# A change to a kernel

A Trainium2 kernel in raw Bass. Each change is traced through the code before it is run; then its result is given, and at the end why.

## The inputs

From the reference program:

~~~python
D_MODEL = 1024
BATCH = 1
SEQ = 512
DEPTH = 2
DEC_BATCH = 8
DEC_SEQ = 1
PAST_LEN = 2048
PAGE_SIZE = 128
N_A_LAYERS = DEPTH // 2
N_B_LAYERS = DEPTH - N_A_LAYERS
H_A = 4
DK_A = D_MODEL // 2 // H_A
DV_A = D_MODEL // H_A
QK_A = H_A * DK_A
VW_A = H_A * DV_A
GATE_RANK = 16
GATE_TAU = 16.0
GLA_CHUNK = 32
IN_A = 2 * QK_A + 2 * VW_A + GATE_RANK
H_B = 8
DH_B = D_MODEL // (2 * H_B)
DV_B = 2 * DH_B
KW_B = H_B * 2 * DH_B
VW_B = H_B * DV_B
Q_BLOCK = 128
N_EXPERTS = 16
N_GROUPS = 4
EXPERTS_PER_GROUP = N_EXPERTS // N_GROUPS
TOP_K = 2
D_FF_EXPERT = D_MODEL // 2
DEEPNORM_ALPHA = (2.0 * DEPTH) ** 0.25
DEEPNORM_BETA = (8.0 * DEPTH) ** -0.25
LN_EPS = 1e-5
RMS_EPS = 1e-6
NEG_BIG = -1e30
kernel_name = 'yoco_gla_diffattn_grouped_moe_step'
~~~

The reference program's inputs, by name, type and shape:

~~~text
x_prompt: float32 [1, 512, 1024]
x_sample: float32 [8, 1, 1024]
c_prompt: float32 [1, 1024]
c_sample: float32 [8, 1024]
state_gla: float32 [1, 8, 4, 128, 256]
cache_k: float32 [160, 128, 8, 128]
cache_v: float32 [160, 128, 8, 128]
page_table: int32 [8, 16]
w_ada: float32 [2, 1024, 6144]
b_ada: float32 [2, 6144]
ln_mix_g: float32 [2, 1024]
ln_mix_b: float32 [2, 1024]
ln_ffn_g: float32 [2, 1024]
ln_ffn_b: float32 [2, 1024]
w_in_a: float32 [1, 1024, 3088]
w_gate_up_a: float32 [1, 16, 512]
b_gate_a: float32 [1, 512]
gn_a: float32 [1, 256]
w_o_a: float32 [1, 1024, 1024]
w_ada_kv: float32 [1024, 2048]
b_ada_kv: float32 [2048]
w_kv: float32 [1024, 2048]
w_q_b: float32 [1, 1024, 1024]
lam_q1: float32 [1, 64]
lam_k1: float32 [1, 64]
lam_q2: float32 [1, 64]
lam_k2: float32 [1, 64]
subln_b: float32 [1, 128]
w_o_b: float32 [1, 1024, 1024]
w_router: float32 [1024, 16]
b_router: float32 [16]
w_exp_gate: float32 [2, 16, 1024, 512]
w_exp_up: float32 [2, 16, 1024, 512]
w_exp_down: float32 [2, 16, 512, 1024]
~~~

## The kernel

This version passes the check below. Parts that the changes do not touch are left out, as marked.

~~~python
import math
from contextlib import ExitStack, nullcontext
import numpy as np
import concourse.bass as bass
from concourse import mybir
F32 = mybir.dt.float32
I32 = mybir.dt.int32
ALU = mybir.AluOpType
ACT = mybir.ActivationFunctionType
AX = mybir.AxisListType
P = 128
D = 1024
KT = D // P
SEQ, NS = 512, 8
TOK = SEQ + NS
TILES = [(i, P) for i in range(SEQ // P)] + [(SEQ // P, NS)]
NTT = len(TILES)
PAST, PAGE = 2048, 128
PAGES = PAST // PAGE
HA, DKA, DVA, CH = 4, 128, 256, 32
HB, DHB, DVB = 8, 64, 128
# ... lines 22 to 27 left out
SLOT_TILES = (2 * TOK + NE * (P - 1)) // P
SLOTS = SLOT_TILES * P
MORE = SLOT_TILES - NE
# ... lines 31 to 34 left out
def m_semaphore(nc, name):
    s = nc.alloc_semaphore(name=name)
    held.append(s)
    return nullcontext(s)
# ... lines 39 to 47 left out
def allocate(nc, ctx):
    m = Mem()
    def sb(name, shape, dt=F32):
        return ctx.enter_context(nc.sbuf_tensor(name, shape, dt))
    m.x = sb("x_res", [P, NTT, D])
    m.xt = sb("xt", [P, KT, SEQ + 32])
    m.M = sb("arena_m", [P, 8 * D])
    m.mod = m.M[:, 0:6 * D].rearrange("p (s v n) -> p s v n", v=3, n=D)
    m.lnr = view(m.M, 6 * D, 2, D)
    m.ident = sb("ident", [P, P])
# ... lines 58 to 68 left out
    m.ct = view(m.small, 224, KT, 32)
    m.W = sb("arena_w", [P, 24576])
    m.R = sb("arena_r", [P, 9984])
    m.ps = [ctx.enter_context(nc.psum_tensor(f"ps{i}", [P, 512], F32)) for i in range(8)]
    m.psd = lambda n: m.ps[n]
    m.modD = nc.dram_tensor("mod_rows", (NVEC, NS + 1, D), F32).ap()
    m.xmD = nc.dram_tensor("xm_rows", (TOK, D), F32).ap()
# ... lines 76 to 80 left out
def view(t, off, *shape):
    n = int(np.prod(shape))
    v = t[:, off:off + n]
    if len(shape) == 2:
        return v.rearrange("p (a b) -> p a b", b=shape[1])
    if len(shape) == 3:
        return v.rearrange("p (a b c) -> p a b c", b=shape[1], c=shape[2])
    return v
def wait(eng, sem, value):
    if not isinstance(value, int) or value > 0:
        eng.wait_ge(sem, value)
def first_chunks(nc, ctx, m, name, src):
    m.wr = [view(m.W, u * 4096, KT, 512) for u in range(2)]
    return [(m.wr[c], src.rearrange("(p k) n -> p k n", k=KT)[:, :, c * 512:(c + 1) * 512],
             ctx.enter_context(m_semaphore(nc, f"{name}_w_in{c}"))) for c in range(2)]
def stage_constants(nc, ctx, m):
    s_z = ctx.enter_context(m_semaphore(nc, "const_filled"))
    s_id = ctx.enter_context(m_semaphore(nc, "ident_ok"))
    with nc.Block() as block:
        @block.gpsimd
        def _(g):
            nc.gpsimd.memset(m.ident[:, :], 0.0).then_inc(s_z, 1)
            nc.gpsimd.memset(m.ones[:, :], 1.0)
            nc.gpsimd.memset(m.mv[:, :, :], 1.0)
            nc.gpsimd.memset(m.xt[:, :, TOK:SEQ + 32], 0.0)
            g.wait_ge(s_z, 1)
            nc.gpsimd.affine_select(out=m.ident[:, :], in_=m.ident[:, :], compare_op=ALU.not_equal, fill=1.0,
                                    base=0, pattern=[[-1, P]], channel_multiplier=1).then_inc(s_id, 1)
        @block.vector
        def _(v):
            v.wait_ge(s_id, 1)
            nc.vector.tensor_reduce(out=m.fold[:, :], in_=m.ident[:, :].rearrange("p (g r) -> p r g", r=32), axis=AX.X, op=ALU.add)
def sample_parts(nc, m, bank, lhs, w):
    for k in range(KT):
        g = k % 4
        last = nc.tensor.matmul(bank[32 * g:32 * g + 32, :], lhs[:, k, :], w[:, k, :], start=(k < 4), stop=(k >= 4),
                                tile_position=(0, 32 * g))
# ... lines 118 to 120 left out
class Ada:
    COLS = 4 * 512
    STEPS = KT // 2
    def __init__(self, nc, ctx, m, a, name, groups, bufs, bias, rows, banks):
        sem = lambda n: ctx.enter_context(m_semaphore(nc, f"{name}_ada_{n}"))
        self.nc, self.m, self.groups = nc, m, groups
        self.bufs = [view(b, 0, 2, self.COLS) for b in bufs]
        self.bias, self.rows, self.banks = bias, rows, banks
        self.w_in = [sem(f"w_in{u}") for u in range(len(bufs))]
        self.b_in, self.used, self.mm, self.ev = (sem(n) for n in ("b_in", "used", "mm", "ev"))
        self.stored = [sem(f"stored{u}") for u in range(len(rows))]
# ... lines 132 to 137 left out
    def load(self, sp, s):
        n, q, u = s // self.STEPS, s % self.STEPS, s % len(self.bufs)
        if q == 0:
            wait(sp, self.mm, n)
            sp.dma_start(self.bias, self.src[n][1].unsqueeze(0)).then_inc(self.b_in, 16)
        wait(sp, self.used, s - len(self.bufs) + 1)
        sp.dma_start(self.bufs[u], self.src[n][0][:, 2 * q:2 * q + 2, :]).then_inc(self.w_in[u], 16)
    def product(self, pe, s):
        n, q, u = s // self.STEPS, s % self.STEPS, s % len(self.bufs)
        bank = self.banks[n % len(self.banks)]
        pe.wait_ge(self.w_in[u], 16 * (s // len(self.bufs) + 1))
        if q == 0:
            wait(pe, self.ev, n - len(self.banks) + 1)
            pe.wait_ge(self.b_in, 16 * n + 16)
            for g in range(4):
                self.nc.tensor.matmul(bank[32 * g:32 * g + 32, :], self.m.ones[0:1, 0:32], self.bias[:, 512 * g:512 * g + 512],
                                      start=True, stop=False, tile_position=(0, 32 * g))
        for k in range(2):
            for g in range(4):
                last = self.nc.tensor.matmul(bank[32 * g:32 * g + 32, :], self.m.ct[:, 2 * q + k, :],
                                             self.bufs[u][:, k, 512 * g:512 * g + 512], start=False,
                                             stop=(q == self.STEPS - 1 and k == 1), tile_position=(0, 32 * g))
        last.then_inc(self.used, 1)
        if q == self.STEPS - 1:
            pe.wait_ge(self.used, s + 1)
            pe.nop().then_inc(self.mm, 1)
    def evacuate(self, eng, copy, n):
        u = n % len(self.rows)
        eng.wait_ge(self.mm, n + 1)
        wait(eng, self.stored[u], 64 * (n // len(self.rows)))
        copy(self.rows[u], self.banks[n % len(self.banks)][:, :]).then_inc(self.ev, 1)
    def store(self, eng, n):
        eng.wait_ge(self.ev, n + 1)
        for g in range(4):
            eng.dma_start(self.m.modD[self.groups[n] + g // 2, :, (g % 2) * 512:(g % 2 + 1) * 512],
                          self.rows[n % len(self.rows)][32 * g:32 * g + NS + 1, :]).then_inc(self.stored[n % len(self.rows)], 16)
    def finish(self, eng):
        for u in range(len(self.rows)):
            wait(eng, self.stored[u], 64 * ((len(self.groups) + len(self.rows) - 1 - u) // len(self.rows)))
# ... lines 177 to 194 stand in the diff
        def _(pe):
            pe.wait_ge(c_in, 32)
            for k in range(KT):
                last = nc.tensor.transpose(m.ps[0][:, k * 16:k * 16 + NS + 1],
                                           crow.rearrange("b (p k) -> b k p", k=KT)[:, k, :],
# ... lines 200 to 218 stand in the diff
def stage_modulate(nc, ctx, m, name, vec, nvec, have=0, x_in=None, keep_rows=False, ahead=()):
    sem = lambda n: ctx.enter_context(m_semaphore(nc, f"{name}_{n}"))
    mod_in, gate_in, xm_ok, tr, cp = (sem(n) for n in ("mod_in", "gate_in", "xm_ok", "transposed", "copied"))
    rows_out = [sem(f"rows_out{u}") for u in range(2)]
    xm = [m.R[:, u * D:(u + 1) * D] for u in range(2)]
    with nc.Block() as block:
        @block.sync
        def _(sp):
            if not have:
                modulation_rows(sp, m, vec, 0, 2, mod_in)
            if have < nvec == 3:
                modulation_rows(sp, m, vec, 2, 3, gate_in)
            for buf, src, loaded in ahead:
                sp.dma_start(buf, src).then_inc(loaded, 16)
            if keep_rows:
                for i, r in TILES:
                    sp.wait_ge(xm_ok, i + 1)
                    sp.dma_start(m.xmD[i * P:i * P + r, :], xm[i % 2][0:r, :]).then_inc(rows_out[i % 2], 16)
                for u in range(2):
                    sp.wait_ge(rows_out[u], 16 * ((NTT + 1 - u) // 2))
            if have < nvec == 3:
                sp.wait_ge(gate_in, 32)
        @block.vector
        def _(v):
            if not have:
                v.wait_ge(mod_in, 32)
            if x_in is not None:
                v.wait_ge(x_in, 32)
            for i, r in TILES:
                kind = i // (NTT - 1)
# ... lines 249 to 257 left out
        def _(pe):
            for i, r in TILES:
# ... lines 260 to 262 left out
                for k in range(KT):
                    last = nc.tensor.transpose(m.ps[4 * (i % 2) + k // 4][:, (k % 4) * P:(k % 4) * P + r],
                                               xm[i % 2][0:r, :].rearrange("t (p k) -> t k p", k=KT)[:, k, :],
                                               m.ident[0:r, 0:r])
                last.then_inc(tr, 1)
        @block.scalar
        def _(s):
            for i, r in TILES:
                s.wait_ge(tr, i + 1)
                for n in range(2):
                    last = nc.scalar.copy(m.xt[:, 4 * n:4 * n + 4, i * P:i * P + r],
                                          m.ps[4 * (i % 2) + n][:, :].rearrange("p (k t) -> p k t", t=P)[:, :, 0:r])
                last.then_inc(cp, 1)
def stage_gla_project(nc, ctx, m, a, ahead):
    sem = lambda n: ctx.enter_context(m_semaphore(nc, f"glap_{n}"))
# ... lines 278 to 282 left out
    m.v = view(m.W, 8192, NTT, D)
    m.r = view(m.W, 13312, NTT, D)
    m.q = view(m.W, 18432, HA, TOK)
    m.k = view(m.W, 18432 + HA * TOK, HA, TOK)
    m.g = m.R[:, 0:HA * TOK]
    m.gp, m.gs = view(m.R, 0, SEQ // P, HA, P), view(m.R, HA * SEQ, HA, NS)
    t1 = m.R[:, HA * TOK:2 * HA * TOK]
    wgd = view(m.R, 2 * HA * TOK, KT, 16)
    wgu = m.R[0:16, 2 * HA * TOK + 128:2 * HA * TOK + 640]
    gd = m.R[0:16, 2 * HA * TOK + 640:2 * HA * TOK + 640 + TOK]
    bg = m.small[:, 0:HA]
    w_src = a["w_in_a"][0].rearrange("(p k) n -> p k n", k=KT)
    ada = Ada(nc, ctx, m, a, "glap", [2, 4, 12, 6], [m.M[:, u * 4096:(u + 1) * 4096] for u in range(2)], m.R[0:1, 7680:7680 + Ada.COLS],
              [m.R[:, 6656 + 512 * u:7168 + 512 * u] for u in range(2)], [m.ps[6], m.ps[7], m.ps[2], m.ps[3]])
    with nc.Block() as block:
        @block.sync
        def _(sp):
            ada_next = {2: range(0, 5), 3: range(5, 9), 4: range(9, 13), 5: range(13, 16)}
            for c in range(1, 6):
                if c >= 2:
                    for step in ada_next[c]:
                        ada.load(sp, step)
# ... lines 305 to 315 left out
        def _(pe):
            for c in range(2):
                pe.wait_ge(w_in[c], 16)
                for h in range(HA):
# ... lines 320 to 322 left out
                    for k in range(KT):
                        w = m.wr[c][:, k, h * P:(h + 1) * P]
                        nc.tensor.matmul(m.ps[n % 2][:, :], w, m.xt[:, k, 0:SEQ], start=(k == 0), stop=(k == KT - 1))
                        last = nc.tensor.matmul(m.ps[2 + n % 2][:, 0:NS], w, m.xt[:, k, SEQ:TOK],
                                                start=(k == 0), stop=(k == KT - 1))
                    last.then_inc(qk_mm, 1)
                    ada.product(pe, n)
            pe.wait_ge(g_in, 48)
            pe.wait_ge(qk_ev, 2 * HA)
            for k in range(KT):
                nc.tensor.matmul(m.ps[0][0:16, :], wgd[:, k, :], m.xt[:, k, 0:SEQ], start=(k == 0), stop=(k == KT - 1))
                last = nc.tensor.matmul(m.ps[1][0:16, 0:NS], wgd[:, k, :], m.xt[:, k, SEQ:TOK],
# ... lines 335 to 337 left out
            for h in range(HA):
                if h >= 1:
                    pe.wait_ge(z_ev, h)
                nc.tensor.matmul(m.ps[2][:, :], wgu[:, h * P:(h + 1) * P], gd[:, 0:SEQ], start=True, stop=True)
                nc.tensor.matmul(m.ps[3][:, 0:NS], wgu[:, h * P:(h + 1) * P], gd[:, SEQ:TOK],
                                 start=True, stop=True).then_inc(z_mm, 1)
            for c in range(4):
                pe.wait_ge(w_in[c % 2], 16 * (c // 2 + 2))
                wait(pe, sh_cp, c)
                sample_parts(nc, m, m.ps[0], m.xt[:, :, SEQ:SEQ + 32], m.wr[c % 2]).then_inc(sh_mm, 1)
                for i in range(NTT - 1):
                    n = c * (NTT - 1) + i
                    wait(pe, *((v_ev, n - 3) if n - 4 < 2 * (NTT - 1) else (r_ev, n - 3 - 2 * (NTT - 1))))
                    if n == 2:
                        pe.wait_ge(ada.ev, 2)
                        pe.wait_ge(z_ev, HA)
                    for k in range(KT):
                        last = nc.tensor.matmul(m.ps[4 + n % 4][:, :], m.xt[:, k, i * P:(i + 1) * P],
                                                m.wr[c % 2][:, k, :], start=(k == 0), stop=(k == KT - 1))
                    last.then_inc(vr_mm, 1)
                    if n >= 2 and n < 10:
                        ada.product(pe, 2 * HA + n - 2)
# ... lines 360 to 363 left out
        def _(s):
            for n in range(2 * HA):
                s.wait_ge(qk_mm, n + 1)
                dst = (m.q, m.k)[n // HA]
                scale = DKA ** -0.5 if n < HA else 1.0
                nc.scalar.activation(dst[:, n % HA, 0:SEQ], m.ps[n % 2][:, :], ACT.Copy, scale=scale)
                nc.scalar.activation(dst[:, n % HA, SEQ:TOK], m.ps[2 + n % 2][:, 0:NS], ACT.Copy,
                                     scale=scale).then_inc(qk_ev, 1)
                if n == HA:
                    ada.store(s, 0)
            ada.store(s, 1)
# ... lines 375 to 377 left out
            nc.scalar.activation(t1, t1, ACT.Exp, scale=-1.0).then_inc(ex, 1)
            s.wait_ge(ex, 1)
            nc.scalar.activation(t1, t1, ACT.Ln, bias=1.0).then_inc(ln, 1)
            for c in range(4):
                s.wait_ge(sh_mm, c + 1)
                wait(s, sm_mm, c)
                nc.scalar.copy(shares, m.ps[0][:, :]).then_inc(sh_cp, 1)
# ... lines 385 to 392 left out
                if 1 <= c <= 2:
                    ada.store(s, 1 + c)
            ada.finish(s)
        @block.vector
        def _(v):
            for n in range(2):
                ada.evacuate(v, nc.vector.tensor_copy, n)
            v.wait_ge(gd_mm, 1)
            nc.vector.tensor_copy(gd[:, 0:SEQ], m.ps[0][0:16, :])
            nc.vector.tensor_copy(gd[:, SEQ:TOK], m.ps[1][0:16, 0:NS]).then_inc(gd_ev, 1)
# ... lines 403 to 406 left out
            for c in range(2):
# ... lines 408 to 411 left out
                if c == 1:
                    ada.evacuate(v, nc.vector.tensor_copy, 2)
# ... lines 414 to 419 left out
                    ada.evacuate(v, nc.vector.tensor_copy, 3)
def stage_gla_prompt(nc, ctx, m, a):
    sem = lambda n: ctx.enter_context(m_semaphore(nc, f"gla_{n}"))
    fill_ok, tab_ok, zero_ok = sem("fill_ok"), sem("tab_ok"), sem("zero_ok")
    dif_ok, exp_ok, fac_ok, kl_tr, kl_ok, at_mm, at_ok, ds_mm, s_ok, o_mm, o_ev, s_out = (
        sem(n) for n in ("dif_ok", "exp_ok", "fac_ok", "kl_tr", "kl_ok", "at_mm", "at_ok", "ds_mm", "s_ok", "o_mm",
                         "o_ev", "s_out"))
    y_fill = sem("y_fill")
    NSUB = P // CH
    NTL = SEQ // P
    off = [HA * TOK]
    def take(*shape):
        v = view(m.R, off[0], *shape)
# ... lines 433 to 438 left out
    S = [view(m.W, u * D, HA, DVA) for u in range(2)]
    QM, KM, L1, L2, QE, KL = ([view(m.W, 2 * D + (6 * u + j) * 512, HA, P) for u in range(2)] for j in range(6))
# ... lines 441 to 448 left out
    with nc.Block() as block:
# ... lines 450 to 458 left out
        def _(v):
# ... lines 460 to 480 left out
            def products(i):
# ... lines 482 to 490 left out
                for n, y in enumerate((k, q)):
                    half = halves(L2[u])[:, :, n, :]
                    V.tensor_tensor(half, halves(y)[:, :, n, :], half, ALU.mult)
# ... lines 494 to 530 left out
        def _(s):
            def exponents(i):
# ... lines 533 to 538 left out
                nc.scalar.activation(KM[u], dmid[u], ACT.Exp, scale=-1.0)
# ... lines 540 to 543 left out
            def key_rows(i):
                s.wait_ge(kl_tr, i + 1)
                wait(s, ds_mm, i - 1)
                nc.scalar.copy(kls[i % 2], kl_ps[i % 2]).then_inc(kl_ok, 1)
            def output(i):
                s.wait_ge(o_mm, i + 1)
                for n in range(2):
                    last = nc.scalar.copy(m.v[:, i, n * 512:(n + 1) * 512], m.ps[6 + n][:, :])
# ... lines 552 to 565 left out
        def _(pe):
            def factors(i):
# ... lines 568 to 570 left out
                for h in range(HA):
                    last = nc.tensor.transpose(kl_ps[u][:, h, :], KL[u][:, h, :], m.ident[:, :])
                last.then_inc(kl_tr, 1)
                wait(pe, at_ok, i - 1)
                for h in range(HA):
                    for c in range(NSUB):
                        r = slice(c * CH, (c + 1) * CH)
                        nc.tensor.matmul(at_ps[u][r, h, r], KM[u][:, h, r], QM[u][:, h, r], start=True, stop=True,
                                         tile_position=(0, c * CH))
                    for c in range(0, NSUB, 2):
                        s_, t_ = slice(c * CH, (c + 1) * CH), slice((c + 1) * CH, (c + 2) * CH)
                        nc.tensor.matmul(at_ps[u][s_, h, t_], L1[u][:, h, s_], L1[u][:, h, t_], start=True, stop=True,
                                         tile_position=(0, c * CH))
                for h in range(HA):
                    last = nc.tensor.matmul(at_ps[u][0:P // 2, h, P // 2:P], L2[u][:, h, 0:P // 2], L2[u][:, h, P // 2:P],
                                            start=True, stop=True, tile_position=(0, 0))
# ... lines 587 to 621 left out
def stage_gla_sample(nc, ctx, m, a):
    sem = lambda n: ctx.enter_context(m_semaphore(nc, f"glas_{n}"))
# ... lines 624 to 626 left out
    st = view(m.W, 0, NS * HA, DVA)
    off = HA * TOK
    eg = view(m.R, off, HA, NS)
    qsel = view(m.R, off + 32, HA, NS * NS)
# ... lines 631 to 633 left out
    with nc.Block() as block:
# ... lines 635 to 654 left out
        def _(v):
            nc.vector.memset(qsel, 0.0)
            v.drain()
            nc.vector.tensor_copy(qsel[:, :, 0:NS * NS:NS + 1], m.q[:, :, SEQ:TOK]).then_inc(qs_ok, 1)
            v.wait_ge(eg_ok, 1)
            for b in range(NS):
# ... lines 661 to 665 left out
                for h in range(HA):
                    last = nc.vector.scalar_tensor_tensor(
                        out=st[:, b * HA + h, :], in0=m.ps[2 * (b % 2) + h // 2][:, (h % 2) * DVA:(h % 2 + 1) * DVA],
                        scalar=m.k[:, h, SEQ + b:SEQ + b + 1], in1=st[:, b * HA + h, :], op0=ALU.mult, op1=ALU.add)
# ... lines 670 to 674 left out
        def _(pe):
# ... lines 676 to 685 left out
            for b in range(NS):
# ... lines 687 to 689 left out
                for h in range(HA):
                    last = nc.tensor.matmul(m.ps[4 + h][32 * h:32 * h + NS, 0:DVA], qsel[:, h, b * NS:(b + 1) * NS],
                                            st[:, b * HA + h, :], start=(b == 0), stop=(b == NS - 1),
                                            tile_position=(0, 32 * h))
            last.then_inc(o_mm, 1)
def stage_mix_output(nc, ctx, m, name, groups, gain, gate_r, factor, w_o, ln_rows, gate_vec, next_vec):
    sem = lambda n: ctx.enter_context(m_semaphore(nc, f"{name}_{n}"))
    gn_in, w_in, eps_ok, sq_ok, sd_ok, row_ok, tr, cp, mm, ev, sh_mm, sh_cp = (sem(n) for n in
        ("gn_in", "w_in", "eps_ok", "sq_ok", "sd_ok", "row_ok", "tr", "cp", "mm", "ev", "sh_mm", "sh_cp"))
# ... lines 699 to 704 left out
    w = view(m.W, 0, KT, D)
    order = [TILES[-1]] + TILES[:-1]
    ln = LayerNorm(nc, ctx, m, name)
    with nc.Block() as block:
# ... lines 709 to 723 left out
        def _(s):
            def transposed(s, n):
                i, r = order[n]
                s.wait_ge(tr, n + 1)
                for c in range(2):
                    last = nc.scalar.copy(m.xt[:, 4 * c:4 * c + 4, i * P:i * P + r],
# ... lines 730 to 732 left out
            for n, (i, r) in enumerate(order):
                s.wait_ge(sq_ok, n + 1)
                nc.scalar.activation(ss[0:r, i, :], ss[0:r, i, :], ACT.Sqrt, scale=1.0 / width, bias=m.small[0:r, 500:501]).then_inc(sd_ok, 1)
# ... lines 736 to 739 left out
                if n == 2:
                    s.wait_ge(sh_mm, 1)
                    for c in range(2):
                        last = nc.scalar.copy(shares[c], m.ps[4 + c][:, :])
# ... lines 744 to 749 left out
        def _(v):
# ... lines 751 to 779 left out
            for n, (i, r) in enumerate(order):
                v.wait_ge(mm, n + 1)
                banks = (6, 7) if n == 0 else (4, 5) if n % 2 else (6, 7)
                ln.mixed(v, i, r, [m.ps[b] for b in banks]).then_inc(ev, 1)
                ln.stats(v, i, r)
                if n:
                    ln.shift(v, *order[n - 1])
            ln.shift(v, *order[-1])
        @block.tensor
        def _(pe):
            def transpose(n):
                i, r = order[n]
                pe.wait_ge(row_ok, n + 1)
                wait(pe, cp, n - 1)
                for k in range(KT):
                    last = nc.tensor.transpose(m.ps[2 * (n % 2) + k // 4][:, (k % 4) * P:(k % 4) * P + r],
                                               m.v[0:r, i, :].rearrange("t (p k) -> t k p", k=KT)[:, k, :],
                                               m.ident[0:r, 0:r])
                last.then_inc(tr, 1)
            def project(n):
                i, r = order[n]
                pe.wait_ge(cp, n + 1)
                wait(pe, ev, n - 1)
                for c in range(2):
                    for k in range(KT):
                        last = nc.tensor.matmul(m.ps[(4 if n % 2 else 6) + c][0:r, :], m.xt[:, k, i * P:i * P + r],
# ... lines 806 to 811 left out
            for n in range(2):
                last = sample_parts(nc, m, m.ps[4 + n], m.xt[:, :, SEQ:SEQ + 32], w[:, :, n * 512:(n + 1) * 512])
# ... lines 814 to 823 left out
class LayerNorm:
    def __init__(self, nc, ctx, m, name):
        sem = lambda n: ctx.enter_context(m_semaphore(nc, f"{name}_ln_{n}"))
        self.nc, self.m = nc, m
        self.var_ok, self.sd_ok, self.bias_ok, self.scaled = (sem(n) for n in ("var_ok", "sd_ok", "bias_ok", "scaled"))
        self.gained, self.done = sem("gained"), sem("done")
# ... lines 830 to 853 left out
    def shift(self, v, i, r):
        nc, m = self.nc, self.m
        self.scales += 1
        v.wait_ge(self.scaled, self.scales)
        nc.vector.tensor_tensor(m.x[0:r, i, :], m.x[0:r, i, :], m.lnr[0:r, 0, :], ALU.mult).then_inc(self.gained, 1)
    def offset(self, g, i, r):
# ... lines 860 to 862 left out
        nc.gpsimd.tensor_tensor(m.x[0:r, i, :], m.x[0:r, i, :], m.lnr[0:r, 1, :], ALU.add).then_inc(self.done, 1)
    def scalar(self, s, i, r):
# ... lines 865 to 867 left out
        nc.scalar.activation(m.rs[0:r, 0, i:i + 1], m.mv[0:r, i, 1:2], ACT.Sqrt, bias=m.small[0:r, 501:502]).then_inc(self.sd_ok, 1)
        s.wait_ge(self.bias_ok, self.sds)
        nc.scalar.activation(m.x[0:r, i, :], m.x[0:r, i, :], ACT.Identity, scale=m.rs[0:r, 0, i:i + 1],
                             bias=m.rs[0:r, 1, i:i + 1]).then_inc(self.scaled, 1)
def expert_weights(nc, ctx, m, l, a):
    return [(n, [view(m.W, (2 * j + u) * 4096, k, 4096 // k) for u in range(2)], a[f"w_exp_{n}"][l],
             [ctx.enter_context(m_semaphore(nc, f"moe{l}_{n}_in{u}")) for u in range(2)], k)
            for j, (n, k) in enumerate((("gate", KT), ("up", KT), ("down", FF // P)))]
def load_expert(sp, m, weights, tile, u, free=None):
# ... lines 877 to 882 left out
def stage_route(nc, ctx, m, l, a, weights):
    sem = lambda n: ctx.enter_context(m_semaphore(nc, f"route{l}_{n}"))
    w_in, ln_in, tab, mm, ev, sel_ok, rk_mm, hot_ok, idx_mm, tri_ok = (sem(n) for n in
        ("w_in", "ln_in", "tab", "mm", "ev", "sel_ok", "rk_mm", "hot_ok", "idx_mm", "tri_ok"))
    ex_ok, wz_ok, sh_mm, sh_cp = (sem(n) for n in ("ex_ok", "wz_ok", "sh_mm", "sh_cp"))
    off = [2 * D]
    def take(*shape):
        v = view(m.R, off[0], *shape)
# ... lines 891 to 894 left out
    before = take(NTT + 1, NE)
# ... lines 896 to 914 left out
    with nc.Block() as block:
# ... lines 916 to 970 left out
        def _(s):
            s.wait_ge(sh_mm, 1)
            nc.scalar.copy(shares[:, 0:SEQ], m.ps[0][:, :]).then_inc(sh_cp, 1)
            s.wait_ge(ev, 1)
            nc.scalar.activation(E, L, ACT.Exp).then_inc(ex_ok, 1)
        @block.vector
        def _(v):
# ... lines 978 to 988 left out
            V.tensor_copy(shares[:, SEQ:SEQ + 32], m.ps[1][:, 0:32]).then_inc(sh_cp, 1)
# ... lines 990 to 998 left out
            V.tensor_tensor(L, L, bc(A1), ALU.subtract).then_inc(ev, 1)
# ... lines 1000 to 1078 left out
            half = MORE // 2
# ... lines 1080 to 1102 left out
def stage_experts(nc, ctx, m, l, weights):
    sem = lambda n: ctx.enter_context(m_semaphore(nc, f"moe{l}_{n}"))
    x_in, y_out = ([sem(f"{n}{u}") for u in range(2)] for n in ("x_in", "y_out"))
    x_tr, x_cp, gu_mm, zeroed, e_ok, h_ok, h_tr, h_cp, d_mm, y_v, y_s = (sem(n) for n in
# ... lines 1107 to 1130 left out
    with nc.Block() as block:
# ... lines 1132 to 1142 left out
        def _(g):
            def step(i, u, t):
                if t is None or t >= 2:
                    g.wait_ge(x_tr, 2 * i + u - 1)
                nc.gpsimd.tensor_copy(ixc[u], m.idx[:, bass.ds(2 * i + u, 1)])
                g.drain()
                g.indirect_dma_start(out=xg[u], out_offset=None, in_=m.xmD,
                                     in_offset=bass.IndirectOffsetOnAxis(ap=ixc[u], axis=0)).then_inc(x_in[u], 16)
# ... lines 1151 to 1154 left out
        def _(pe):
            def x_transpose(i, u, first):
                pe.wait_ge(x_in[u], 16 * i + 16)
                if not first:
                    pe.wait_ge(x_cp, 2 * i + u)
# ... lines 1160 to 1162 left out
                last.then_inc(x_tr, 1)
# ... lines 1164 to 1170 left out
            def both_halves(done, full, product):
                product(0).then_inc(done, 1)
                with pe.If_ne(full.val, 0):
                    product(1).then_inc(done, 1)
                with pe.Else():
                    pe.nop().then_inc(done, 1)
            def is_full(tile):
                return pe.value_load(m.full[0:1, tile], min_val=0, max_val=1)
            def down(u, n, wd_value, full):
# ... lines 1180 to 1183 left out
                def product(a):
                    for k in range(FT):
                        for c in range(2):
                            at = 64 * (a if c == 0 else 1 - a)
                            last = nc.tensor.matmul(psy[c][at:at + 64, :], ht[u][:, k, 64 * (1 - a):64 * (2 - a)],
                                                    wd[u][:, k, c * 512:(c + 1) * 512],
                                                    start=(k == 0), stop=(k == FT - 1), tile_position=(0, at))
                    return last
                both_halves(d_mm, full, product)
            def step(i, u, t):
                n = 2 * i + u
                full = is_full(bass.ds(n, 1))
                pe.wait_ge(x_cp, n + 1)
# ... lines 1197 to 1200 left out
                def product(a):
                    for k in range(KT):
                        for ps, w, at in ((psg, wg, 64 * a), (psu, wu, 64 * (1 - a))):
                            last = nc.tensor.matmul(ps[at:at + 64, :], xgt[u][:, k, 64 * a:64 * (a + 1)], w[u][:, k, :],
                                                    start=(k == 0), stop=(k == KT - 1), tile_position=(0, at))
                    return last
# ... lines 1207 to 1221 left out
        def _(s):
            def x_copy(u, n):
                s.wait_ge(x_tr, n + 1)
                wait(s, gu_mm, 2 * n - 2)
                for c in range(2):
                    last = nc.scalar.copy(xgt[u][:, 4 * c:4 * c + 4, :], pst[c][:, :].rearrange("p (k t) -> p k t", t=P))
                last.then_inc(x_cp, 1)
            def h_copy(u, n):
                s.wait_ge(h_tr, n + 1)
                wait(s, d_mm, 2 * n - 2)
                nc.scalar.copy(ht[u], psh[:, :].rearrange("p (k t) -> p k t", t=P)).then_inc(h_cp, 1)
            def y_store(u, n, done):
                s.wait_ge(d_mm, 2 * n + 2)
                wait(s, y_out[u], done)
                nc.scalar.copy(ys[u][0:64, 512:1024], psy[1][64:128, :])
                nc.scalar.copy(ys[u][64:128, 512:1024], psy[1][0:64, :]).then_inc(y_s, 1)
# ... lines 1238 to 1240 left out
            def step(i, u, t):
# ... lines 1242 to 1249 left out
                if t != LAST:
                    x_copy(1 - u, n + 1)
                if t != 0:
                    y_store(1 - u, n - 1, 16 * (i + u - 1))
            x_copy(0, 0)
# ... lines 1255 to 1258 left out
        def _(v):
# ... lines 1260 to 1263 left out
            def y_copy(u, n, done):
                v.wait_ge(d_mm, 2 * n + 2)
                wait(v, y_out[u], done)
# ... lines 1267 to 1277 left out
def stage_combine(nc, ctx, m, l, a, stores=None, next_vec=None, ada_groups=()):
    sem = lambda n: ctx.enter_context(m_semaphore(nc, f"comb{l}_{n}"))
# ... lines 1280 to 1284 left out
    ada = ada_groups and Ada(nc, ctx, m, a, f"comb{l}", ada_groups, [m.W[:, u * 4096:(u + 1) * 4096] for u in range(4)],
                             m.R[0:1, 7 * D:9 * D], [m.R[:, 4 * D + 512 * u:4 * D + 512 * (u + 1)] for u in range(2)],
                             [m.ps[0], m.ps[1]])
    with nc.Block() as block:
        @block.tensor
        def _(pe):
            for step in range(len(ada_groups) * Ada.STEPS):
                ada.product(pe, step)
        @block.gpsimd
        def _(g):
            for i, r in TILES:
# ... lines 1296 to 1301 left out
                if i >= 3:
                    ln.offset(g, *TILES[i - 3])
            for i, r in TILES[-3:]:
                ln.offset(g, i, r)
        @block.vector
        def _(v):
            nc.vector.memset(m.small[:, 501:502], LN_EPS).then_inc(w_ok, 1)
            for i, r in TILES:
# ... lines 1310 to 1316 left out
                if i:
                    ln.shift(v, *TILES[i - 1])
            ln.shift(v, *TILES[-1])
        @block.scalar
        def _(s):
            def weigh(i, r):
                s.wait_ge(y_in[i % 2], 32 * (i // 2 + 1))
                y1 = y[i % 2][0]
                nc.scalar.activation(y1[0:r, :], y1[0:r, :], ACT.Copy, scale=m.wts[0:r, 0, i:i + 1]).then_inc(y1_ok, 1)
            s.wait_ge(w_ok, 1)
            weigh(*TILES[0])
            for i, r in TILES:
                if i + 1 < NTT:
                    weigh(*TILES[i + 1])
                ln.scalar(s, i, r)
            for n in range(len(ada_groups)):
                ada.evacuate(s, nc.scalar.copy, n)
                ada.store(s, n)
            if ada_groups:
                ada.finish(s)
        @block.sync
        def _(sp):
            for step in range(len(ada_groups) * Ada.STEPS):
                ada.load(sp, step)
# ... lines 1341 to 1343 left out
            if stores is not None:
                for i, r in TILES:
                    sp.wait_ge(ln.done, i + 1)
# ... lines 1347 to 1350 left out
def stage_shared_kv(nc, ctx, m, a, ahead, next_vec):
    sem = lambda n: ctx.enter_context(m_semaphore(nc, f"kv_{n}"))
    w_in = [loaded for _, _, loaded in ahead]
    mm, ev, out, mod_in = sem("mm"), sem("ev"), sem("stored"), sem("next_mod_in")
    sh_mm, sh_cp, sm_mm, sm_ev = (sem(n) for n in ("sh_mm", "sh_cp", "sm_mm", "sm_ev"))
    shares = m.R[:, 6144:6656]
    m.kk = view(m.W, 13312, NTT, D)
    m.vv = view(m.W, 18432, NTT, D)
    w_src = a["w_kv"].rearrange("(p k) n -> p k n", k=KT)
    with nc.Block() as block:
        @block.sync
        def _(sp):
# ... lines 1363 to 1366 left out
            for j, (t, name) in enumerate(((m.kk, "k"), (m.vv, "v"))):
                sp.wait_ge(ev, 2 * (NTT - 1) * (j + 1))
# ... lines 1369 to 1375 left out
        def _(pe):
            for c in range(4):
                pe.wait_ge(w_in[c % 2], 16 * (c // 2 + 1))
                wait(pe, sh_cp, c)
                sample_parts(nc, m, m.ps[0], m.xt[:, :, SEQ:SEQ + 32], m.wr[c % 2]).then_inc(sh_mm, 1)
                for i in range(NTT - 1):
                    n = c * (NTT - 1) + i
                    wait(pe, ev, n - 3)
                    for k in range(KT):
                        last = nc.tensor.matmul(m.ps[4 + n % 4][:, :], m.xt[:, k, i * P:(i + 1) * P],
# ... lines 1386 to 1391 left out
        def _(s):
            for c in range(4):
                s.wait_ge(sh_mm, c + 1)
                wait(s, sm_mm, c)
                nc.scalar.copy(shares, m.ps[0][:, :]).then_inc(sh_cp, 1)
                s.wait_ge(sm_mm, c + 1)
                nc.scalar.copy((m.kk, m.vv)[c // 2][0:NS, NTT - 1, (c % 2) * 512:(c % 2 + 1) * 512],
                               m.ps[1][0:NS, :]).then_inc(sm_ev, 1)
        @block.vector
        def _(v):
            for c in range(4):
                for i in range(NTT - 1):
                    n = c * (NTT - 1) + i
                    v.wait_ge(mm, n + 1)
                    nc.vector.tensor_copy((m.kk, m.vv)[c // 2][:, i, (c % 2) * 512:(c % 2 + 1) * 512],
                                          m.ps[4 + n % 4][:, :]).then_inc(ev, 1)
def stage_queries(nc, ctx, m, a, ahead):
    sem = lambda n: ctx.enter_context(m_semaphore(nc, f"q_{n}"))
    w_in = [loaded for _, _, loaded in ahead]
    mm, ev, smm, sev, qs_out, l_in, l_sum, l_exp, l_row, l_mm, tab0, tab1, tab2, tab3 = (sem(n) for n in
        ("mm", "ev", "smm", "sev", "qs_out", "l_in", "l_sum", "l_exp", "l_row", "l_mm", "tab0", "tab1", "tab2", "tab3"))
    m.qt = view(m.R, 0, HB, SEQ)
# ... lines 1414 to 1416 left out
    C, CP, GRP, NP = 2 * HB, 32, 4, PAGES + 1
    m.sample_at = 23552
    nd = m.W[:, m.sample_at + 580:m.sample_at + 580 + PAGES]
    m.bt = view(m.W, m.sample_at + NP * C, NP, C)
    m.lw = view(m.W, m.sample_at + 600, GRP, CP)
# ... lines 1422 to 1434 left out
    with nc.Block() as block:
# ... lines 1436 to 1445 left out
        def _(g):
            nc.gpsimd.iota(m.dist, pattern=[[1, SEQ]], base=P - SEQ, channel_multiplier=-1,
                           allow_small_or_imprecise_dtypes=True).then_inc(tab0, 1)
            g.wait_ge(tab0, 1)
            nc.gpsimd.affine_select(out=m.dist, in_=m.dist, compare_op=ALU.is_ge, fill=NEG, base=SEQ - P,
                                    pattern=[[-1, SEQ]], channel_multiplier=1).then_inc(tab1, 1)
# ... lines 1452 to 1475 left out
        def _(pe):
            for c in range(2):
                pe.wait_ge(w_in[c], 16)
                for j in range(4):
                    n = 4 * c + j
                    wait(pe, ev, n - 1)
                    for k in range(KT):
                        last = nc.tensor.matmul(m.ps[n % 2][:, :], m.wr[c][:, k, j * P:(j + 1) * P], m.xt[:, k, 0:SEQ],
# ... lines 1484 to 1486 left out
                sample_parts(nc, m, m.ps[5], m.xt[:, :, SEQ:SEQ + 32], m.wr[c]).then_inc(sh_mm, 1)
# ... lines 1488 to 1492 left out
        def _(s):
            for n in range(HB):
                s.wait_ge(mm, n + 1)
                nc.scalar.activation(m.qt[:, n, :], m.ps[n % 2][:, :], ACT.Copy, scale=DHB ** -0.5).then_inc(ev, 1)
            for c in range(2):
                s.wait_ge(smm, c + 1)
                nc.scalar.activation(qs[:, c * 512:(c + 1) * 512], m.ps[2 + c][0:NS, :], ACT.Copy,
                                     scale=DHB ** -0.5).then_inc(sev, 1)
# ... lines 1501 to 1530 left out
def stage_attention(nc, ctx, m, a):
    sem = lambda n: ctx.enter_context(m_semaphore(nc, f"at_{n}"))
# ... lines 1533 to 1544 left out
    NQ = SEQ // P
    C, CP = 2 * HB, 32
    NP = PAGES + 1
    base = 4608
    khr = view(m.R, base, NQ, P)
# ... lines 1550 to 1560 left out
    xtf = m.xt[:, :, :].rearrange("p k t -> p (k t)")
# ... lines 1562 to 1564 left out
    NV, NPOOL = NP - len(g_pages), len(g_pages)
# ... lines 1566 to 1568 left out
    S, BT, lw = view(m.W, o1, NP, C), m.bt, m.lw
# ... lines 1570 to 1574 left out
    PR = view(m.R, base + 1536, NP, CP)
# ... lines 1576 to 1579 left out
    def seqs(eng, body):
        body(0)
        body(1)
        with eng.Fori(2, NS - 1) as b:
            body(b)
        body(NS - 1)
    with nc.Block() as block:
# ... lines 1587 to 1645 left out
        def _(pe):
            def k_transpose(h):
                pe.wait_ge(kr_ok, h + 1)
                wait(pe, kt_ok, h)
                for j in range(NQ):
                    last = nc.tensor.transpose(KT_B[:, j * P:(j + 1) * P], khr[:, j, :], m.ident[:, :])
                last.then_inc(k_tr, 1)
            def finish(u, i, h):
                pe.wait_ge(c_ok, u + 1)
                wait(pe, c_cp, u)
                for j in range(i + 1):
                    last = nc.tensor.transpose(CT_B[:, j * P:(j + 1) * P], SP[i % 2][0][:, j * P:(j + 1) * P], m.ident[:, :])
                last.then_inc(c_tr, 1)
                pe.wait_ge(c_cp, u + 1)
                wait(pe, o_ev, u)
                for j in range(i + 1):
                    last = nc.tensor.matmul(O_B[:, (i % 2) * DVB:(i % 2 + 1) * DVB], ct[i % 2][:, j * P:(j + 1) * P],
                                            m.vv[:, j, bass.ds(h * DVB, DVB)], start=(j == 0), stop=(j == i))
                last.then_inc(o_mm, 1)
            def values(b, p):
                half = p % 2
# ... lines 1667 to 1669 left out
                bufs = vp[2 * half:2 * half + 2]
# ... lines 1671 to 1674 left out
                elif isinstance(b, int) and b == NS - 1 and p >= 2:
                    pe.wait_ge(v_in[half], 32 * (VG // 2 * b + 2))
                else:
                    pe.wait_ge(v_in[half], 32 * (VG // 2 * b + p // 2 + 1))
                for n in range(2):
                    c = slice(n * 512, (n + 1) * 512)
                    for j in (2 * p, 2 * p + 1):
                        g = j % GRP
                        last = nc.tensor.matmul(PSO[n][g * CP:(g + 1) * CP, :], PR[:, j, :], bufs[j % 2][:, c],
                                                start=(j < GRP), stop=(j >= PAGES - GRP and g > 0), tile_position=(0, g * CP))
                if p == VG - 1:
                    pe.wait_ge(vn_in, 16 * b + 16)
                    for n in range(2):
                        last = nc.tensor.matmul(PSO[n][0:CP, :], PR[:, PAGES, :], vn[:, n * 512:(n + 1) * 512],
                                                start=False, stop=True, tile_position=(0, 0))
# ... lines 1690 to 1696 left out
            def softmax(b):
                pe.wait_ge(mx_ok, b + 1)
                nc.tensor.transpose(MISC[0:C, 0:P], m1, m.ident[:, :]).then_inc(mx_tr, 1)
# ... lines 1700 to 1703 left out
            def body(b):
                st = isinstance(b, int)
                for i in range(NQ):
# ... lines 1707 to 1721 left out
                    if i:
                        finish(u - 1, i - 1, b)
# ... lines 1724 to 1728 left out
                finish(NQ * b + NQ - 1, NQ - 1, b)
# ... lines 1730 to 1737 left out
        def _(s):
            def stage(h):
                wait(s, k_tr, h)
                nc.scalar.copy(khr, m.kk[:, 0:NQ, bass.ds(h * P, P)]).then_inc(kr_ok, 1)
            def q_copy(h):
                wait(s, sc_mm, NQ * h)
                nc.scalar.copy(qh, m.qt[:, bass.ds(h, 1), :].rearrange("p a t -> p (a t)"))
            def k_copy(h):
                s.wait_ge(k_tr, h + 1)
                nc.scalar.copy(kth, KT_B[:, :]).then_inc(kt_ok, 1)
            def c_copy(u, i):
                s.wait_ge(c_tr, u + 1)
                wait(s, o_mm, u - 1)
                nc.scalar.copy(ct[i % 2][:, 0:(i + 1) * P], CT_B[:, 0:(i + 1) * P]).then_inc(c_cp, 1)
            def row_out(b):
                s.wait_ge(or_mm, b + 1)
                wait(s, o_out, 16 * b)
                for n in range(2):
                    last = nc.scalar.copy(orow[:, n * 512:(n + 1) * 512], SC_B[n][0:1, :])
# ... lines 1757 to 1759 left out
            def body(b):
                st = isinstance(b, int)
                for i in range(NQ):
# ... lines 1763 to 1766 left out
                    for j in range(2):
                        x = SP[i % 2][j][:, 0:(i + 1) * P]
                        last = nc.scalar.activation(x, x, ACT.Exp, bias=mx[i % 2][:, j:j + 1], accum_out=ls[i % 2][:, j:j + 1])
# ... lines 1770 to 1789 left out
        def _(v):
# ... lines 1791 to 1805 left out
            def unit(b, i):
# ... lines 1807 to 1810 left out
                for j in range(2):
                    V.scalar_tensor_tensor(out=SP[i % 2][j][:, 0:w], in0=m.dist[:, SEQ - w:SEQ], scalar=m.slope[:, bass.ds(b, 1)],
# ... lines 1813 to 1824 left out
            def sum_page(b, j):
# ... lines 1826 to 1829 left out
                else:
                    v.wait_ge(dp_ok, NV * b + j // 4 + 1)
# ... lines 1832 to 1841 left out
            def body(b):
# ... lines 1843 to 1865 left out
                v.wait_ge(mx_tr, b + 1)
                V.tensor_reduce(out=mr, in_=MISC[0:C, 0:P], axis=AX.X, op=ALU.max)
                v.drain()
                V.tensor_scalar(dg, m.ident[0:C, 0:C], mr, None, ALU.mult).then_inc(mr_ok, 1)
                keep(NQ * b + NQ - 2, NQ - 2, b)
                v.wait_ge(mb_mm, b + 1)
                V.tensor_tensor(S, S, MISC[:, P:P + C].unsqueeze(1).to_broadcast([P, NP, C]), ALU.subtract).then_inc(sh_ok, 1)
                if not (st and b == 0):
                    fold(b - 1)
                v.wait_ge(e_ok, b + 1)
                V.tensor_reduce(out=lsum, in_=PR[:, :, 0:C].rearrange("p j c -> p c j"), axis=AX.X, op=ALU.add)
                v.drain()
                V.tensor_copy(lw[:, :, 0:C], lsum.unsqueeze(1).to_broadcast([P, GRP, C])).then_inc(l_ok, 1)
                v.wait_ge(l_mm, b + 1)
                V.reciprocal(cf, MISC[:, 160:161])
                v.drain()
                V.tensor_tensor(cf, cf, m.coef, ALU.mult)
                v.drain()
            seqs(v, body)
            keep(HB * NQ - 1, NQ - 1, HB - 1)
            fold(NS - 1)
            v.drain()
            V.memset(m.xt[:, :, TOK:SEQ + 32], 0.0)
OUTS = [("y_prompt", (1, SEQ, D)), ("y_sample", (NS, 1, D)), ("s_prompt", (1, 1, HA, DKA, DVA)),
        ("s_sample", (1, NS, HA, DKA, DVA)), ("k_prompt", (1, SEQ // PAGE, PAGE, HB, 2 * DHB)),
        ("v_prompt", (1, SEQ // PAGE, PAGE, HB, DVB)), ("k_sample", (NS, 1, HB, 2 * DHB)),
        ("v_sample", (NS, 1, HB, DVB))]
def build(nc, a):
    held.clear()
    with ExitStack() as ctx:
# ... lines 1896 to 1904 stand in the diff
        stage_mix_output(nc, ctx, m, "glao", HA, a["gn_a"][0], True, 1.0, a["w_o_a"][0],
                         (a["ln_mix_g"][0], a["ln_mix_b"][0]), 2, 3)
        free_semaphores(nc)
        stage_modulate(nc, ctx, m, "ffn0", 3, 3, have=2, keep_rows=True)
        weights = expert_weights(nc, ctx, m, 0, a)
        stage_route(nc, ctx, m, 0, a, weights)
        stage_experts(nc, ctx, m, 0, weights)
        stage_combine(nc, ctx, m, 0, a, next_vec=12, ada_groups=(8, 10))
        free_semaphores(nc)
        w_first = first_chunks(nc, ctx, m, "kv", a["w_kv"])
        stage_modulate(nc, ctx, m, "kvm", 12, 2, have=2, ahead=w_first)
        stage_shared_kv(nc, ctx, m, a, w_first, 6)
        w_first = first_chunks(nc, ctx, m, "q", a["w_q_b"][0])
        stage_modulate(nc, ctx, m, "mix1", 6, 3, have=3, ahead=w_first)
        stage_queries(nc, ctx, m, a, w_first)
        stage_attention(nc, ctx, m, a)
        free_semaphores(nc)
        stage_mix_output(nc, ctx, m, "diffo", HB, a["subln_b"][0], False, 1.0 - LAM_INIT, a["w_o_b"][0],
                         (a["ln_mix_g"][1], a["ln_mix_b"][1]), None, 9)
        stage_modulate(nc, ctx, m, "ffn1", 9, 3, have=2, keep_rows=True)
        weights = expert_weights(nc, ctx, m, 1, a)
        stage_route(nc, ctx, m, 1, a, weights)
        stage_experts(nc, ctx, m, 1, weights)
        stage_combine(nc, ctx, m, 1, a, stores=(a["y_prompt"], a["y_sample"]))
def kernel(**inputs):
    import numpy as _np
    import concourse.bacc as _bacc
    from concourse import mybir as _mybir
    from concourse.bass_utils import run_bass_kernel_spmd as _run
    nc = _bacc.Bacc("TRN2", target_bir_lowering=False, num_devices=1)
# ... lines 1935 to 1944 left out
~~~

## The check

Each version is built for the chip and then run in the instruction-level simulator with its race detector on. The run must end, and the outputs must be finite and agree with the reference within bounds. A version can fail by a data race, a semaphore race, a deadlock, NaN or inf, wrong values, a read of memory that it has not written, or a refusal by the build. The simulator fills memory that was never written with NaN and refuses most reads of bytes that still belong to an earlier tile. The race detector takes semaphore waits and drains, with what follows from them, as order. Queue order serves between TensorE's matmuls and transposes, except in the row-tile case below; on another engine it does not order a compute instruction's write after an earlier compute instruction's read, whatever the distance. It also counts as data races, when nothing orders them, two engines on one PSUM bank and 32-partition quadrant, reads included; two matmuls from different row tiles of one tiling mode into one bank and quadrant; and two Pool instructions in which different Q7 cores both read or both write the same 16 partitions, the cores being counted from each operand's start partition. A wait on an engine's compute instruction covers its earlier compute instructions. Most reads of SBUF or PSUM bytes last written under another tensor's name are refused, padding included.

## Change 1, to the kernel above

~~~diff
--- before.py
+++ after.py
@@ -177,18 +177,27 @@
 def stage_ada(nc, ctx, m, a, load_x, ahead):
     sem = lambda n: ctx.enter_context(m_semaphore(nc, n))
     c_in, ct_ps, ct_ok, zeroed = sem("c_in"), sem("ct_ps"), sem("ct_ok"), sem("ct_zeroed")
+    x_in, x_tr, x_cp0, x_cp1, vec_mm, vec_ok = (sem(n) for n in
+        ("x_in", "x_tr", "x_cp0", "x_cp1", "vec_mm", "vec_ok"))
     crow = m.R[0:NS + 1, 0:D]
     ada = Ada(nc, ctx, m, a, "mix0", [0], [m.W[:, (2 + u) * 4096:(3 + u) * 4096] for u in range(4)], m.R[0:1, D:3 * D],
               [m.R[:, 3 * D:3 * D + 512]], [m.ps[1]])
+    rows = ada.rows[0]
+    NV = 2 * (NS + 1)
+    vec_ps = m.ps[0][:, 0:KT * NV].rearrange("p (k n) -> p k n", n=NV)
+    vec = view(m.R, 4 * D, KT, NV)
+    half = Ada.STEPS // 2
     with nc.Block() as block:
         @block.sync
         def _(sp):
             sp.dma_start(crow[0:NS, :], a["c_sample"]).then_inc(c_in, 16)
             sp.dma_start(m.R[NS:NS + 1, 0:D], a["c_prompt"]).then_inc(c_in, 16)
-            for q in range(Ada.STEPS):
+            for q in range(half):
                 ada.load(sp, q)
-            sp.dma_start(m.x[:, 0:NTT - 1, :], load_x[0].rearrange("b (i p) n -> p (b i) n", p=P)).then_inc(load_x[2], 16)
-            sp.dma_start(m.x[0:NS, NTT - 1, :], load_x[1].rearrange("b s n -> (b s) n")).then_inc(load_x[2], 16)
+            sp.dma_start(m.x[:, 0:NTT - 1, :], load_x[0].rearrange("b (i p) n -> p (b i) n", p=P)).then_inc(x_in, 16)
+            sp.dma_start(m.x[0:NS, NTT - 1, :], load_x[1].rearrange("b s n -> (b s) n")).then_inc(x_in, 16)
+            for q in range(half, Ada.STEPS):
+                ada.load(sp, q)
             for buf, src, loaded in ahead:
                 sp.dma_start(buf, src).then_inc(loaded, 16)
         @block.tensor
@@ -200,19 +209,62 @@
                                            m.ident[0:NS + 1, 0:NS + 1])
             last.then_inc(ct_ps, 1)
             pe.wait_ge(ct_ok, 1)
-            for q in range(Ada.STEPS):
+            for q in range(half):
                 ada.product(pe, q)
+            pe.wait_ge(x_in, 32)
+            for i, r in TILES:
+                wait(pe, x_cp0, i - 2)
+                wait(pe, x_cp1, i - 2)
+                for k in range(KT):
+                    last = nc.tensor.transpose(m.ps[2 + 2 * (i % 3) + k // 4][:, (k % 4) * P:(k % 4) * P + r],
+                                               m.x[0:r, i, :].rearrange("t (p k) -> t k p", k=KT)[:, k, :], m.ident[0:r, 0:r])
+                last.then_inc(x_tr, 1)
+            for q in range(half, Ada.STEPS):
+                ada.product(pe, q)
+            pe.wait_ge(ada.ev, 1)
+            columns = rows.rearrange("p (j k) -> p k j", k=KT)
+            picks = m.ident[:, :].rearrange("p (v h r) -> p h v r", v=2, h=2)
+            for k in range(KT):
+                for h in range(2):
+                    last = nc.tensor.matmul(vec_ps[64 * h:64 * h + 64, k, :].rearrange("p (v b) -> p v b", v=2), columns[:, k, :],
+                                            picks[:, h, :, 0:NS + 1], start=True, stop=True, tile_position=(0, 64 * h))
+            last.then_inc(vec_mm, 1)
+        def x_copy(eng, copy, done, i, r, c):
+            eng.wait_ge(x_tr, i + 1)
+            copy(m.xt[:, 4 * c:4 * c + 4, i * P:i * P + r],
+                 m.ps[2 + 2 * (i % 3) + c][:, :].rearrange("p (k t) -> p k t", t=P)[:, :, 0:r]).then_inc(done, 1)
+        shift = lambda k: vec[:, k, NS:NS + 1]
+        scale = lambda k: vec[:, k, NV - 1:NV]
         @block.vector
         def _(v):
             nc.vector.memset(m.ct, 0.0).then_inc(zeroed, 1)
             v.wait_ge(zeroed, 1)
             v.wait_ge(ct_ps, 1)
             nc.vector.tensor_copy(m.ct[:, :, 0:NS + 1], m.ps[0][:, 0:16 * KT].rearrange("p (k c) -> p k c", c=16)[:, :, 0:NS + 1]).then_inc(ct_ok, 1)
+            for i, r in TILES:
+                x_copy(v, nc.vector.tensor_copy, x_cp1, i, r, 1)
+            v.wait_ge(vec_mm, 1)
+            nc.vector.tensor_copy(vec[:, :, 0:NS + 1], vec_ps[:, :, 0:NS + 1])
+            nc.vector.tensor_scalar(vec[:, :, NS + 1:NV], vec_ps[:, :, NS + 1:NV], 1.0, None, ALU.add).then_inc(vec_ok, 1)
+            v.drain()
+            v.wait_ge(x_cp0, NTT)
+            v.wait_ge(x_cp1, NTT)
+            for k in range(3, KT):
+                nc.vector.tensor_scalar(m.xt[:, k, 0:SEQ], m.xt[:, k, 0:SEQ], scale(k), shift(k), ALU.mult, ALU.add)
+            own = m.xt[:, :, SEQ:TOK]
+            nc.vector.tensor_tensor(own, own, vec[:, :, NS + 1:NV - 1], ALU.mult)
+            v.drain()
+            nc.vector.tensor_tensor(own, own, vec[:, :, 0:NS], ALU.add)
         @block.scalar
         def _(s):
+            for i, r in TILES:
+                x_copy(s, nc.scalar.copy, x_cp0, i, r, 0)
             ada.evacuate(s, nc.scalar.copy, 0)
-            ada.store(s, 0)
-            ada.finish(s)
+            s.wait_ge(vec_ok, 1)
+            s.wait_ge(x_cp0, NTT)
+            s.wait_ge(x_cp1, NTT)
+            for k in range(3):
+                nc.scalar.activation(m.xt[:, k, 0:SEQ], m.xt[:, k, 0:SEQ], ACT.Identity, scale=scale(k), bias=shift(k))
 def modulation_rows(sp, m, vec, v0, v1, done):
     sp.dma_start(m.mod[0:NS, 1, v0:v1, :], m.modD[vec + v0:vec + v1, 0:NS, :].rearrange("v b n -> b v n")).then_inc(done, 16)
     sp.dma_start(m.mod[:, 0, v0:v1, :], m.modD[vec + v0:vec + v1, NS, :].partition_broadcast(P)).then_inc(done, 16)
@@ -1896,9 +1948,7 @@
         m = allocate(nc, ctx)
         stage_constants(nc, ctx, m)
         w_first = first_chunks(nc, ctx, m, "glap", a["w_in_a"][0])
-        x_in = ctx.enter_context(m_semaphore(nc, "x_in"))
-        stage_ada(nc, ctx, m, a, (a["x_prompt"], a["x_sample"], x_in), w_first)
-        stage_modulate(nc, ctx, m, "mix0", 0, 2, x_in=x_in)
+        stage_ada(nc, ctx, m, a, (a["x_prompt"], a["x_sample"]), w_first)
         stage_gla_project(nc, ctx, m, a, w_first)
         stage_gla_prompt(nc, ctx, m, a)
         stage_gla_sample(nc, ctx, m, a)
~~~

### Trace

1. The hunks, in order.
   - Hunk 1 (setup and sync): adds semaphores `x_in, x_tr, x_cp0, x_cp1, vec_mm, vec_ok`. It adds `vec_ps` (bank 0, 8*18 = 144 columns) and `vec` (R columns 4096..4239). It puts the x DMAs between ada loads 0,1 and 2,3, on a local `x_in`.
   - Hunk 2 (engines): PE splits the products 2+2, transposes x into banks 2..7, then picks the modulation into columns of bank 0. Vector and Scalar copy x into `m.xt` and modulate in place. `ada.store` and `ada.finish` go.
   - Hunk 3 (build): removes the outer `x_in` and the "mix0" `stage_modulate`.

2. Sync queue. `ada.load(sp, q)` for s=0..3 calls `wait(sp, self.used, s - 4 + 1)`, value at most 0, so nothing is emitted. `wait(sp, self.mm, 0)` is skipped too. Bufs 0..3 occupy W 8192..24575, and the ahead chunks W 0..8191. Both x DMAs increment `x_in`, 32 in all, and the only wait is `pe.wait_ge(x_in, 32)`, the full total, so no partial count is ambiguous.

3. PE, products. s=0 waits w_in[0]>=16 and b_in>=16, then bias matmuls with start=True open four separate quadrants of bank 1. s=0,1 add to them. The transposes that follow go to other banks, so bank 1's written bits survive. s=2,3 continue with start=False. At s=3, `pe.wait_ge(used, 4)` precedes the nop that increments `mm`, so the nop does not signal early.

4. PE, transposes. Banks are i=0: 2,3; i=1: 4,5; i=2: 6,7; i=3: 2,3; i=4: 4,5. Waits with i-2 are: none for i=0..2, 1 at i=3, 2 at i=4. Tile 3 needs tile 0 copied, which is count 1. Tile 4 needs tile 1, which is count 2. Both `x_cp0` and `x_cp1` are awaited, so no engine still reads either bank. Vector reads the odd bank and Scalar the even one, never the same bank. The last tile has r=8; its output [128,8] in each 128-column slot matches `[:, :, 0:r]` in the copy.

5. Could this cycle? Vector reaches its x copies after `ct_ok`, which depends only on `ct_ps`. Scalar starts at `x_tr`. PE at i=3 needs one copy from each, fed by x_tr=1. After its five copies Scalar waits mm>=1, which PE reaches without needing anything more from Scalar. PE then waits `ada.ev`, supplied by the evacuation, whose stored wait has value 0. `vec_mm` feeds Vector, and `vec_ok` feeds Scalar. The chain is acyclic.

6. Is the pick right? Bank 1 partition 32g+b, column c holds vector g//2, feature (g%2)*512+c, as the old `store` shows. `columns[:, k, j]` is `rows[:, 8j+k]`. `picks[:, h, v, r]` is the identity column 64v+32h+r, hence g=2v+h. The output is partition 64h+j, and feature 512h+8j+k equals 8*(64h+j)+k. The xt layout is `"t (p k) -> t k p"`, feature 8p+k, so they agree. Slot v*9+b: b=8 is the prompt, because `m.R[NS:NS+1, 0:D]` is loaded with c_prompt.

7. Does the pick meet garbage? It contracts all 128 partitions of `rows`. The bias matmul writes all 32 rows of each quadrant, and `m.ct` was memset over its 32 columns, so rows 9..31 hold bias plus zero: finite. The evacuation copies the full `[:, :]`. Zero times finite adds nothing.

8. Operand legality. The stationary operand is [128,64], the moving one [128,2,9], and the output [64,2,9] at partition 64h with `tile_position=(0, 64 * h)`: column tile equals start partition. Every write uses row tile 0. Each of the 16 matmuls has start=True onto its own columns, with nothing accumulating, so the bit clearing described in the Trainium skill's "PSUM — Partial Sum Buffer" page harms no sum.

9. Bank 0 reuse. Vector reads bank 0 into `m.ct` and increments `ct_ok`; PE waits for it before any product, so also before the picks. Vector reads `vec_ps` only after `vec_mm`, and PE leaves bank 0 alone afterwards in this block.

10. Space in R: crow 0..1023, bias 1024..3071, rows 3072..3583, vec 4096..4239. These are disjoint and inside 9984.

11. Vector after `vec_mm`. It copies slots 0..8, adds 1.0 to slots 9..17 with `vec_ok`, then `v.drain()`. The scalar operands `scale(k)` (slot 17) and `shift(k)` (slot 8) are read after the drain. The Trainium skill's "VectorE: DVE Perf Modes" page warns that a same-engine [P,1] scalar can be read stale; that drain covers it. Scalar waits `vec_ok`, which covers the earlier tensor_copy under the check's rule.

12. In-place xt work. Scalar's copies wrote k=0..3 and Vector's k=4..7. Vector modulates k=3..7 over 0:512: k=3 was Scalar's and is ordered by `v.wait_ge(x_cp0, NTT)`; 4..7 are its own, ordered by `x_cp1`. Scalar modulates k=0..2 after `x_cp0` reaches 5. The k split is disjoint at 0:512. Does the sample strip clash? `own` is columns 512..519 for all k, touched by Vector alone in this phase; Scalar's tile-4 copies are covered by x_cp0=5. Multiply, `v.drain()`, add: the read after write is ordered. Both inputs start at partition 0, so the quadrants match.

13. Arithmetic. Columns get x*(1+scale)+shift, with slot order shift then scale. The body of the old modulate (lines 249 to 257) is left out, so the order of the vectors and the added 1 cannot be compared there. The diff names them deliberately and consistently for prompt and samples.

14. What falls away with modulate? `mod_in`, `rows_out` and the rest are private to it. modD rows 0 and 1 had it as their printed reader; later printed readers use 2, 3, 6, 9 and 12. `m.M` is next filled by the glap Ada loads before use. Columns TOK..543 of xt keep the zeros from `stage_constants`, which no new copy touches, so `sample_parts` reads defined bytes.

15. The last xt writes carry no semaphore, and `stage_gla_project` has PE read them. The block's end must order them. In the passing code `stage_constants` leaves `m.ident`, whose `s_id` only Vector awaits, and PE reads it in `stage_ada` after waiting for `c_in` alone; that evidences an ordering block exit. The x DMA is complete through PE's wait before that same exit. The semaphore total falls: six added, eight removed.

16. Forecast: no fault was found. The riskiest new access is the in-place modulation of xt k=3 and `own`, written earlier by Scalar and closed by `v.wait_ge(x_cp0, NTT)`. The remaining doubt lies in the unseen modulate body and in any hidden dependence on it. A pass is expected.

Verdict before the run: it passes the check (chance of passing: 88 in 100).

### Result

The version passed the check. It also gave the right result on a Trainium2 chip.

## Why change 1 passed

A near version failed with a semaphore race:

~~~text
SemaphoreRace: DVE (I-215) increments semaphore 110:x_cp from 2 to 3 and is not ordered after PE (I-152)'s wait for it >= 2, which can be met by Activation (I-238) (incremented it to 2) and also by this update: on hardware the wait may pass after either.
~~~

From that version to this one:

~~~diff
--- before.py
+++ after.py
@@ -178,5 +178,6 @@
     sem = lambda n: ctx.enter_context(m_semaphore(nc, n))
     c_in, ct_ps, ct_ok, zeroed = sem("c_in"), sem("ct_ps"), sem("ct_ok"), sem("ct_zeroed")
-    x_in, x_tr, x_cp, vec_mm, vec_ok, vec1_ok = (sem(n) for n in ("x_in", "x_tr", "x_cp", "vec_mm", "vec_ok", "vec1_ok"))
+    x_in, x_tr, x_cp0, x_cp1, vec_mm, vec_ok = (sem(n) for n in
+        ("x_in", "x_tr", "x_cp0", "x_cp1", "vec_mm", "vec_ok"))
     crow = m.R[0:NS + 1, 0:D]
     ada = Ada(nc, ctx, m, a, "mix0", [0], [m.W[:, (2 + u) * 4096:(3 + u) * 4096] for u in range(4)], m.R[0:1, D:3 * D],
@@ -213,5 +214,6 @@
             pe.wait_ge(x_in, 32)
             for i, r in TILES:
-                wait(pe, x_cp, 2 * (i - 2))
+                wait(pe, x_cp0, i - 2)
+                wait(pe, x_cp1, i - 2)
                 for k in range(KT):
                     last = nc.tensor.transpose(m.ps[2 + 2 * (i % 3) + k // 4][:, (k % 4) * P:(k % 4) * P + r],
@@ -228,8 +230,8 @@
                                             picks[:, h, :, 0:NS + 1], start=True, stop=True, tile_position=(0, 64 * h))
             last.then_inc(vec_mm, 1)
-        def x_copy(eng, copy, i, r, c):
+        def x_copy(eng, copy, done, i, r, c):
             eng.wait_ge(x_tr, i + 1)
             copy(m.xt[:, 4 * c:4 * c + 4, i * P:i * P + r],
-                 m.ps[2 + 2 * (i % 3) + c][:, :].rearrange("p (k t) -> p k t", t=P)[:, :, 0:r]).then_inc(x_cp, 1)
+                 m.ps[2 + 2 * (i % 3) + c][:, :].rearrange("p (k t) -> p k t", t=P)[:, :, 0:r]).then_inc(done, 1)
         shift = lambda k: vec[:, k, NS:NS + 1]
         scale = lambda k: vec[:, k, NV - 1:NV]
@@ -241,10 +243,11 @@
             nc.vector.tensor_copy(m.ct[:, :, 0:NS + 1], m.ps[0][:, 0:16 * KT].rearrange("p (k c) -> p k c", c=16)[:, :, 0:NS + 1]).then_inc(ct_ok, 1)
             for i, r in TILES:
-                x_copy(v, nc.vector.tensor_copy, i, r, 1)
+                x_copy(v, nc.vector.tensor_copy, x_cp1, i, r, 1)
             v.wait_ge(vec_mm, 1)
-            nc.vector.tensor_scalar(vec[:, :, NS + 1:NV], vec_ps[:, :, NS + 1:NV], 1.0, None, ALU.add).then_inc(vec1_ok, 1)
-            v.wait_ge(vec_ok, 1)
-            v.wait_ge(vec1_ok, 1)
-            v.wait_ge(x_cp, 2 * NTT)
+            nc.vector.tensor_copy(vec[:, :, 0:NS + 1], vec_ps[:, :, 0:NS + 1])
+            nc.vector.tensor_scalar(vec[:, :, NS + 1:NV], vec_ps[:, :, NS + 1:NV], 1.0, None, ALU.add).then_inc(vec_ok, 1)
+            v.drain()
+            v.wait_ge(x_cp0, NTT)
+            v.wait_ge(x_cp1, NTT)
             for k in range(3, KT):
                 nc.vector.tensor_scalar(m.xt[:, k, 0:SEQ], m.xt[:, k, 0:SEQ], scale(k), shift(k), ALU.mult, ALU.add)
@@ -256,11 +259,9 @@
         def _(s):
             for i, r in TILES:
-                x_copy(s, nc.scalar.copy, i, r, 0)
+                x_copy(s, nc.scalar.copy, x_cp0, i, r, 0)
             ada.evacuate(s, nc.scalar.copy, 0)
-            s.wait_ge(vec_mm, 1)
-            nc.scalar.copy(vec[:, :, 0:NS + 1], vec_ps[:, :, 0:NS + 1]).then_inc(vec_ok, 1)
             s.wait_ge(vec_ok, 1)
-            s.wait_ge(vec1_ok, 1)
-            s.wait_ge(x_cp, 2 * NTT)
+            s.wait_ge(x_cp0, NTT)
+            s.wait_ge(x_cp1, NTT)
             for k in range(3):
                 nc.scalar.activation(m.xt[:, k, 0:SEQ], m.xt[:, k, 0:SEQ], ACT.Identity, scale=scale(k), bias=shift(k))
~~~

The easiest place to break is the hand-back of banks 2 to 7 to TensorE. Scalar empties the even bank of each pair and Vector the odd one, and neither engine waits for the other during these copies. At i=3 TensorE overwrites banks 2 and 3, so it needs tile 0's copy from both engines.

This version has `wait(pe, x_cp0, i - 2)` and `wait(pe, x_cp1, i - 2)`. Each semaphore has one incrementing engine, so 1 at i=3 and 2 at i=4 each name one particular copy.

The near version had both engines increment `x_cp` and waited for `2 * (i - 2)`. The message shows PE's wait for >= 2 met by Activation's increment to 2, while DVE's increment from 2 to 3 is not ordered after it. Two Scalar copies, of tiles 0 and 1, could make that 2 with Vector still reading bank 3. Such an overwrite is not run; the message names the wait and the two increments of `x_cp`, not the data.

The deciding rule, which the message bears out: an increment that a `>=` wait did not count, but that could also meet it in place of a counted one, must be ordered after the wait or after the increments that it counted. The Trainium skill's "DMA: Bandwidth & Descriptors" page describes the same arithmetic for two DMAs sharing one semaphore.

The final totals `x_cp0` and `x_cp1` at `NTT` order the in-place work on `m.xt`. The drain and `vec_ok` order the reads of `vec`.

The trace in hindsight. The forecast was right. Step 4 decided it: counts 1 and 2 on each of `x_cp0` and `x_cp1`, both awaited before a bank pair is reused. It did not say that each has a single incrementing engine, which is what the near version lacked. Step 16 ranked the in-place `m.xt` work as riskiest instead.

Step 13 rested on the left-out modulate body, and step 15 inferred the block-exit ordering from passing code. The check's pass settles the values and that ordering in the simulator; the right result on the chip supports both there.

To carry over. To carry over: when two engines share the emptying of buffers that a third refills, check that the semaphore of each wait is raised by one engine's compute instructions only, or that every increment it does not count is ordered after it or after those it counted, because otherwise a summed count can be reached by the faster engine alone.
